# A change to a kernel

A Trainium2 kernel in raw Bass. Each change is traced through the code before it is run; then its result is given, and at the end why.

## The inputs

From the reference program:

~~~python
D_MODEL = 1024
BATCH = 1
SEQ = 2048
DEPTH = 1
D_MIX = D_MODEL
D_RET = D_MIX // 2
D_POOL = D_MIX - D_RET
RET_HEADS = 8
RET_HEAD_DIM = D_RET // RET_HEADS
RET_CHUNK = 128
ROPE_BASE = 10000.0
POOL_WINDOWS = (2, 4, 8, 16)
POOL_GROUPS = len(POOL_WINDOWS)
POOL_GROUP_DIM = D_POOL // POOL_GROUPS
D_IN_PROJ = 4 * D_RET + D_POOL
N_EXPERTS = 32
TOP_K = 4
D_EXPERT = D_MODEL
SWIGLU_LIMIT = 7.0
SWIGLU_ALPHA = 1.702
PLE_DIM = 256
NORM_EPS = 1e-5
GN_EPS = 1e-5
D_MIX_2 = D_MODEL
ATTN_WIDTH = D_MIX_2 // 2
SSM_WIDTH = D_MIX_2 - ATTN_WIDTH
QK_NOPE_DIM = 128
QK_ROPE_DIM = 64
V_HEAD_DIM = 128
N_ATTN_HEADS = ATTN_WIDTH // V_HEAD_DIM
Q_RANK = D_MODEL // 4
KV_RANK = D_MODEL // 8
ROPE_THETA = 10000.0
Q_BLOCK = 128
SSM_GROUP_CH = 16
SSM_GROUPS = SSM_WIDTH // SSM_GROUP_CH
SSM_STATE = 64
DT_MIN = 1e-3
DT_MAX = 1e-1
EPS = 1e-6
SPLITS = (Q_RANK, KV_RANK, QK_ROPE_DIM, ATTN_WIDTH, SSM_WIDTH, SSM_WIDTH)
D_IN = sum(SPLITS)
_drawn_inputs = setup_inputs
def setup_inputs(seed=0):
    out = dict(first_inputs(seed))
    for name, value in second_inputs(seed + 1).items():
        if name != "x":
            out[name + "_2"] = value
    return out
def setup_inputs(seed=0):
    import zlib
    import numpy as np
    out = dict(_drawn_inputs(seed))
    spreads = {}
    factors = {'expert_b_gate_up': 4.244,
     'expert_b_down': 3.424,
     'norm_ple_w': 37.163,
     's5_lam_re_2': 200.0,
     'b_glu_2': 8.0,
     's5_lam_im_2': 30.176,
     's5_log_dt_2': 31.552,
     's5_b_re_2': 41.736,
     's5_b_im_2': 42.016,
     's5_c_re_2': 41.368,
     's5_c_im_2': 41.968}
    for name, (base, spread) in spreads.items():
        noise = np.random.default_rng([zlib.crc32(name.encode()), seed]).standard_normal(out[name].shape)
        drawn = base * np.exp(spread * noise) if base else spread * noise
        out[name] = __import__('jax').numpy.asarray(drawn.astype(out[name].dtype))
    for name, factor in factors.items():
        out[name] = (out[name] * factor).astype(out[name].dtype)
    return out
~~~

## The kernel

This version passes the check below. Parts that the changes do not touch are left out, as marked.

~~~python
from contextlib import ExitStack
import math
import numpy as np
import concourse.bass as bass
from concourse import mybir
F32 = mybir.dt.float32
I32 = mybir.dt.int32
U32 = mybir.dt.uint32
ALU = mybir.AluOpType
ACT = mybir.ActivationFunctionType
AX = mybir.AxisListType.X
P = 128
SEQ, D = 2048, 1024
TILES = SEQ // P
KD = D // P
BANK = 512
# ... lines 17 to 20 left out
PROJ = 4 * D_RET + 512
LOG_GAMMA = [math.log1p(-(2.0 ** (-5 - h))) for h in range(HEADS)]
NORM_EPS, GN_EPS = 1e-5, 1e-5
ROPE_HALF = 32
# ... lines 25 to 30 left out
E, TOPK, CAP = 32, 4, SEQ
# ... lines 32 to 37 left out
        self.eng, self.sem, self.base, self.n = eng, sem, 0, 0
    def start(self, base):
        self.base, self.n = base, 0
    def link(self, ins):
        self.n += 1
        ins.then_inc(self.sem, 1)
        self.eng.wait_ge(self.sem, self.base + self.n)
# ... lines 45 to 67 left out
def rsqrt(dve, ch, y, x, t, done=None):
# ... lines 69 to 89 left out
OUT_FIRST, OUT_LAST = 8, 16
# ... lines 91 to 94 left out
def mixer_phase(nc, I, S):
    with ExitStack() as ctx:
        sb = lambda name, shape, dt=F32: ctx.enter_context(nc.sbuf_tensor(name, shape, dt))
# ... lines 98 to 100 left out
        stage = sb("mixer_stage", [P, 5 * 1024])
        slots = [stage[:, n * 1024:(n + 1) * 1024] for n in range(SLOTS_IN)]
        HW = PROJ // 2
        raw_in = [stage[:, n * HW:(n + 1) * HW] for n in range(4)]
# ... lines 105 to 122 left out
        before = sb("before", [P, P])
# ... lines 124 to 135 left out
        sin = sb("sin", [P, TILES, ROPE_HALF])
        cos = sb("cos", [P, TILES, ROPE_HALF])
# ... lines 138 to 151 left out
        turns = rope_a
# ... lines 153 to 157 left out
        ang = sT[:, 4:8, :].rearrange("p a (t f) -> p (a t) f", f=ROPE_HALF)
# ... lines 159 to 184 left out
        TR = pb("TR", 2 * BANK)
# ... lines 186 to 199 left out
        ctx.enter_context(nc.allow_non_contiguous_dma(reason="small vectors, a word per partition"))
# ... lines 201 to 342 left out
            def body(t):
                pool.wait_ge(s["pos_done"], t + 1)
                pool.sem_inc(s["slots_seen"], 1)
                for k in range(TOPK):
                    pool.indirect_dma_start(
                        S["tok_list"], bass.IndirectOffsetOnAxis(ap=pos_cur[:, k:k + 1], axis=0),
                        tok_cur[:, :], None).then_inc(s["scattered"], 16)
# ... lines 350 to 650 left out
        def _(pe):
# ... lines 652 to 684 left out
            def project_out(part, n, half, c, skipped):
                out, first, j = TR[:, n * BANK:(n + 1) * BANK], 4 * (1 - part), OUT_FIRST + 4 * part + 2 * n
# ... lines 687 to 821 left out
STAGES = 5
# ... lines 823 to 826 left out
KP = 2
# ... lines 828 to 830 left out
def split_product(pe, out, high, low, short, w_high, w_low, ks, first, last):
    for k in ks:
        pe.matmul(out, high(k), w_high(k), start=(k == first), stop=False)
# ... lines 834 to 837 left out
def gate_rows(w_lo):
    return w_lo[:, 0:GU_CHUNKS, :, :].rearrange("p c k n -> p (c k n)").bitcast(F32).rearrange("p (k n) -> p k n", n=D)
def expert_phase(nc, I, S):
    with ExitStack() as ctx:
        sb = lambda name, shape, dt=F32: ctx.enter_context(nc.sbuf_tensor(name, shape, dt))
        pb = lambda name, w: ctx.enter_context(nc.psum_tensor(name, [P, w], F32))
# ... lines 844 to 850 stand in the diff
        ids = sb("ids", [P, 1], I32)
        rows = sb("rows", [P, D])
        x_hl = sb("x_hl", [P, KD, 2, P], F32R)
        x_hi, x_lo = (x_hl[:, :, n, :] for n in range(2))
        x_bf = sb("x_bf", [P, KD, P], BF16)
# ... lines 856 to 860 left out
        gate, up = (pre[:, :].rearrange("p (j two) -> p j two", two=2)[:, :, n] for n in range(2))
# ... lines 862 to 871 left out
        st_in = [sem(f"st_in{b}") for b in range(STAGES)]
        bg_in = [s[f"bg_in{c}"] for c in range(GU_CHUNKS)]
        ctx.enter_context(nc.allow_non_contiguous_dma(reason="a tile's token numbers, a word per partition"))
        s.update({f"st_in{b}": x for b, x in enumerate(st_in)})
        ctx.callback(clear_semaphores, nc, dict(s))
        s.update({n: S["keep"].enter_context(nc.semaphore(n)) for n in ("ids_in", "rows_in")})
# ... lines 878 to 881 left out
        def experts(eng, first, mid, last):
# ... lines 883 to 893 left out
            eng.sem_inc(s["tables_seen"], 1)
# ... lines 895 to 908 left out
        def _(sp):
            def load(m, e):
                c, ks, staged = place(m)
                name, col = ("expert_w_gate_up", c) if c < GU_CHUNKS else ("expert_w_down", c - GU_CHUNKS)
                w = I[name][0, bass.ds(e, 1), ks.start * P:ks.stop * P, col * BANK:(col + 1) * BANK].squeeze(0)
                sp.dma_start(staged, w.rearrange("(k p) n -> p k n", p=P)).then_inc(st_in[m % STAGES], 16)
            e = read(sp, "order", 0, E - 1)
            for m in range(N_UNITS):
                if m >= STAGES:
                    sp.wait_ge(s["lo_done"], m - STAGES + 1)
                load(m, e)
            with sp.Fori(1, E) as i:
                e = read(sp, "order", i, E - 1)
                for m in range(N_UNITS):
                    sp.wait_ge(s["lo_done"], i * N_UNITS + (m - STAGES + 1))
                    load(m, e)
            for k in range(KD):
# ... lines 926 to 931 stand in the diff
            make_identity(pool, ch, ident[:, :], s["ident_ready"])
            pool.wait_ge(S["scattered"], 16 * TOPK * TILES)
            pool.sem_inc(s["ids_seen"], 1)
            def gather(slot, g, n):
# ... lines 936 to 939 left out
                pool.sem_inc(s["rows_free"], 1)
                pool.wait_ge(s["ids_in"], g * 32 + 32)
                pool.sem_inc(s["ids_seen"], 1)
# ... lines 943 to 945 left out
                pool.sem_inc(s["ids_free"], 1)
# ... lines 947 to 950 left out
            def first(i, g):
# ... lines 952 to 959 left out
        def _(act):
# ... lines 961 to 969 left out
            def high(e, m):
                c, ks, staged = place(m)
                act.wait_ge(st_in[m % STAGES], (e * (N_UNITS // STAGES) + (m // STAGES + 1)) * 16)
                act.activation(w_hi[:, c, ks, :], staged, ACT.Copy).then_inc(s["hi_done"], 1)
            def tanh_of(g, c, n=P):
# ... lines 975 to 977 left out
                act.activation(act_of(c)[0:n], gate[0:n], ACT.Tanh, scale=ALPHA / 2).then_inc(s["tanh_ready"], 1)
# ... lines 979 to 994 left out
            def first(i, g):
# ... lines 996 to 1064 left out
            act.sem_inc(s["y_stored"], 16)
# ... lines 1066 to 1076 left out
            act.sem_inc(s["y_seen"], 1)
        @block.vector
        def _(dve):
            ch = Chain(dve, s["dve_chain"])
            dve.sem_inc(s["gu_taken"], 1)
            dve.sem_inc(s["y_taken"], 1)
            def low(e, m):
                c, ks, staged = place(m)
                dve.wait_ge(s["hi_done"], e * N_UNITS + (m + 1))
                dve.tensor_tensor(w_lo[:, c, ks, :], staged, w_hi[:, c, ks, :], ALU.subtract).then_inc(s["lo_done"], 1)
            def x_low(g):
                dve.wait_ge(s["x_hi_ready"], g + 1)
                dve.tensor_tensor(x_lo[:, :, :], TX[:, :].rearrange("p (k c) -> p k c", c=P), x_hi[:, :, :],
                                  ALU.subtract).then_inc(s["x_ready"], 1)
            def a_low(g, n, rows=P):
                ks = A_PARTS[n]
                dve.wait_ge(s["a_hi_ready"], g * 3 + (n + 1))
                dve.scalar_tensor_tensor(a_hl[:, ks, 1, 0:rows], turned(ks)[:, :, 0:rows], 0.5, a_hl[:, ks, 0, P - rows:P],
                                         ALU.mult, ALU.subtract).then_inc(s["a_ready"], 1)
            def gates(e, g, c, n=P):
# ... lines 1097 to 1108 left out
                dve.tensor_scalar(gate[0:n], gate[0:n], LIMIT, None, ALU.min).then_inc(s["gate_ready"], 1)
# ... lines 1110 to 1118 left out
                    dve.sem_inc(s["dve_chain"], EXPERT_LINKS - ch.n)
# ... lines 1120 to 1126 left out
            def first(i, g):
# ... lines 1128 to 1173 left out
            def tables():
# ... lines 1175 to 1194 left out
                dve.sem_inc(s["tables_ready"], 1)
# ... lines 1196 to 1199 left out
            shape = [P, TILES * TOPK, E]
# ... lines 1201 to 1219 left out
            def last(e, g, n):
                if n is None:
                    for c, work in enumerate((row_starts, experts_of_rows, rows_of_pairs)):
                        gates(e, g, c)
                        dve.sem_inc(s["low_free"], 1)
# ... lines 1225 to 1229 left out
                    dve.sem_inc(s["low_free"], 1)
# ... lines 1231 to 1271 left out
        def _(pe):
# ... lines 1273 to 1349 left out
            pe.sem_inc(s["xT_ps"], 1)
            pe.wait_ge(s["ident_ready"], 1)
            transpose_rows(0)
            experts(pe, lambda i, g: tile(i, g, new=True), lambda i, t, g: tile(i, g, HALF), lambda i, g, after: tile(i, g))
EXPERT_LINKS = 4 * GU_CHUNKS + 1
PLE = 256
Q_RANK, KV_RANK, ROPE_D, ATTN_W, SSM_W = 256, 128, 64, 512, 512
Z_COLS = Q_RANK + KV_RANK + ROPE_D + ATTN_W + 2 * SSM_W
Z_KV, Z_KR, Z_GA = Q_RANK, Q_RANK + KV_RANK, Q_RANK + KV_RANK + ROPE_D
# ... lines 1359 to 1364 stand in the diff
    ch.link(dve.tensor_scalar(total, total, 1.0 / count, eps, ALU.mult, ALU.add))
    rsqrt(dve, ch, y, total, t, done)
INV_RMS_LINKS = 12
def combine_phase(nc, I, S):
    with ExitStack() as ctx:
        sb = lambda name, shape, dt=F32: ctx.enter_context(nc.sbuf_tensor(name, shape, dt))
        pb = lambda name, w: ctx.enter_context(nc.psum_tensor(name, [P, w], F32))
        sem = lambda name: ctx.enter_context(nc.semaphore(name))
        w_gate = gate_rows(S["w_lo_gate"])
        w_ple = sb("w_ple", [P, PLE // P, D])
        w_hi = sb("w_in2_hi", [P, KD, Z_COLS], F32R)
        w_lo = sb("w_in2_lo", [P, KD, Z_COLS], BF16)
        gain_ple = sb("gain_ple", [P, KD])
        gain_pre = sb("gain_pre", [P, KD])
        gain_final = sb("gain_final", [P, D])
        ident = sb("ident3", [P, P])
        slots = [sb(f"slots{u}", [P, TOPK], I32) for u in range(2)]
        y_rows = S["w_lo_gate"][:, GU_CHUNKS:, :, :].rearrange("p c k n -> p (c k n)").bitcast(F32).rearrange("p (k n) -> p k n", n=D)
        h = sb("h", [P, 2, D])
        p_sb = sb("p_sb", [P, 2, PLE])
        hT = sb("hT", [P, KD, P])
        pT = sb("pT", [P, PLE // P, P])
# ... lines 1387 to 1427 stand in the diff
        @block.sync
        def _(sp):
            def load(t, par):
                sp.dma_start(h[:, par, :], h_t[bass.ds(t, 1)].squeeze(0)).then_inc(s["h_loaded"], 16)
                sp.dma_start(p_sb[:, par, :], p_t[bass.ds(t, 1)].squeeze(0)).then_inc(s["h_loaded"], 16)
            def store(t, par, has_next):
                sp.wait_ge(s["x2_done"], t + 1)
                sp.dma_start(x2_t[bass.ds(t, 1)].squeeze(0), h[:, par, :]).then_inc(s["x2_stored"], 16)
                if has_next:
                    sp.wait_ge(s["sumsq_2"], t + 1)
                    sp.wait_ge(s["x2T_ps"], t + 1)
                    sp.wait_ge(s["x2_stored"], t * 16 + 16)
                    load(t + 2, par)
                sp.wait_ge(s["z_sb"], (t + 1) * len(Z_CHUNKS))
                sp.wait_ge(s["z_normed"], t + 1)
                if not is_step(t, 0):
                    sp.wait_ge(s["z_stored"], t * 16)
                sp.dma_start(z_t[bass.ds(t, 1)].squeeze(0), z_sb[:, par, :]).then_inc(s["z_stored"], 16)
            load(0, 0)
            sp.dma_start(gain_ple[:, :], I["norm_ple_w"][0].rearrange("(k p) -> p k", p=P)).then_inc(s["gain_ple_in"], 16)
            sp.dma_start(gain_pre[:, :], I["pre_norm_g_2"][0].rearrange("(k p) -> p k", p=P)).then_inc(s["gains"], 16)
            sp.dma_start(gain_final[:, :], I["final_norm_w"].partition_broadcast(P)).then_inc(s["gains"], 16)
            for k in range(PLE // P):
# ... lines 1451 to 1461 stand in the diff
            for r, name in enumerate(("s5_b_re_2", "s5_b_im_2")):
                for d in range(2):
                    src = I[name][0, d].rearrange("(q g) p h -> q (g p) h", g=2).rearrange("q r h -> r q h")
                    sp.dma_start(b_raw[:, r, d * QS:(d + 1) * QS, :], src).then_inc(s["b_in"], 16)
            for t in (0, 1):
                store(t, t, True)
            with sp.Fori(1, TILES // 2 - 1) as i:
# ... lines 1469 to 1472 left out
            sp.wait_ge(s["x2_stored"], 16 * TILES)
            sp.wait_ge(s["z_stored"], 16 * TILES)
        @block.gpsimd
        def _(pool):
            ch = Chain(pool, s["pool_chain"])
            make_identity(pool, ch, ident[:, :], s["ident_ready"])
            def gather(t, par, has_prev):
                if has_prev:
                    pool.wait_ge(s["y_used"], t)
                    pool.sem_inc(s["y_seen"], 1)
                ch.link(pool.tensor_copy(slots[par][:, :], S["pos"][:, bass.ds(t * TOPK, TOPK)]))
                pool.sem_inc(s["y_seen"], 1)
# ... lines 1485 to 1488 left out
                pool.sem_inc(s["y_seen"], 1)
            gather(0, 0, False)
            gather(1, 1, True)
            base = ch.n
            with pool.Fori(1, TILES // 2) as i:
# ... lines 1494 to 1510 stand in the diff
                act.wait_ge(s["h2_done"], t + 1)
                act.activation(squares[:, :], h[:, par, :], ACT.Square, accum_out=ss_h[:, :]).then_inc(s["sumsq_h"], 1)
            def copy_hT(t):
                act.wait_ge(s["hT_ps"], t + 1)
                act.activation(hT[:, 0:4, :], TR[:, 0:BANK], ACT.Copy)
                act.activation(hT[:, 4:8, :], TR[:, BANK:], ACT.Copy).then_inc(s["hT_sb"], 1)
            def copy_pT(t):
                act.wait_ge(s["pT_ps"], t + 1)
                act.activation(pT[:, :, :], PP[:, 0:PLE], ACT.Copy).then_inc(s["pT_sb"], 1)
# ... lines 1520 to 1526 left out
            def gate(t):
                act.wait_ge(s["g_ps"], t + 1)
                act.wait_ge(s["rstd_h_ready"], t + 1)
                act.activation(tanh[:, 0:BANK], G[:, 0:BANK], ACT.Tanh, scale=rstd_h[:, :])
                act.activation(tanh[:, BANK:], G[:, BANK:], ACT.Tanh, scale=rstd_h[:, :]).then_inc(s["tanh_done"], 1)
# ... lines 1532 to 1537 left out
            def copy_z(t, par, n, has_prev):
                lo, hi = Z_CHUNKS[n]
                act.wait_ge(s["z_ps"], t * len(Z_CHUNKS) + (n + 1))
                if n == 0:
                    act.wait_ge(s["rstd_2_ready"], t + 1)
                    if has_prev:
                        act.wait_ge(s["z_stored"], t * 16 - 16)
                act.activation(z_sb[:, par, lo:hi], Z[n % 2][:, 0:hi - lo], ACT.Copy,
                               scale=rstd_2[:, par:par + 1]).then_inc(s["z_sb"], 1)
            def square_z(t, par):
                act.wait_ge(s["z_sb"], t * len(Z_CHUNKS) + 1)
                if not is_step(t, 0):
                    act.wait_ge(s["z_normed"], t)
                act.activation(squares[:, 0:Z_KV], z_sb[:, par, 0:Z_KV], ACT.Square, accum_out=ss_z[:, 0:1])
                act.activation(squares[:, Z_KV:Z_KR], z_sb[:, par, Z_KV:Z_KR], ACT.Square, accum_out=ss_z[:, 1:2]).then_inc(s["sumsq_z"], 1)
            def high_weights(halves):
                for n in halves:
                    act.wait_ge(s[f"proj_in{n % 4}"], 16 * (n // 4 + 1))
                    act.activation(half_of(w_hi, n), raw_in[n % 4], ACT.Copy,
                                   scale=gain_pre[:, n // 2:n // 2 + 1]).then_inc(s["proj_hi"], 1)
            def body(t, par, has_this, has_next, has_prev):
                if not is_step(t, 0):
                    copy_x2T(t - 1)
                if has_this:
                    gate(t)
                    square_3(t, par)
                if not is_step(t, 0):
                    copy_z(t - 1, 1 - par, 0, has_prev)
                if has_this:
                    square_2(t, par)
                if not is_step(t, 0):
                    act.wait_ge(s["sumsq_2"], t + (1 if has_this else 0))
                    square_z(t - 1, 1 - par)
                    copy_z(t - 1, 1 - par, 1, has_prev)
                    if has_next:
                        act.wait_ge(s["sumsq_z"], t)
                        square_h(t + 1, 1 - par)
                    copy_z(t - 1, 1 - par, 2, has_prev)
# ... lines 1576 to 1598 stand in the diff
            high_weights((11, 12))
            square_2(0, 0)
            copy_pT(1)
            high_weights(range(13, 16))
            body(1, 1, True, True, False)
            body(2, 0, True, True, False)
            with act.Fori(1, TILES // 2 - 2) as i:
# ... lines 1606 to 1612 left out
        def _(dve):
            ch = Chain(dve, s["dve_chain"])
            def low_x2(t):
                dve.wait_ge(s["x2T_ps"], t + 1)
                for n in range(2):
                    dve.wait_ge(s["x2_hi_ready"], t * 2 + (n + 1))
                    dve.tensor_tensor(x2_lo[:, 4 * n:4 * n + 4, :], TR[:, n * BANK:(n + 1) * BANK].rearrange("p (k c) -> p k c", k=4),
                                      x2_hi[:, 4 * n:4 * n + 4, :], ALU.subtract).then_inc(s["x2T_sb"], 1)
            def add_rows(t, par):
                dve.wait_ge(s["y_in"], t * (16 * TOPK) + 16 * TOPK)
                dve.wait_ge(s["h_loaded"], t * 32 + 32)
# ... lines 1624 to 1629 left out
                dve.sem_inc(s["y_used"], 1)
                dve.sem_inc(s["h2_done"], 1)
# ... lines 1632 to 1635 left out
            def finish(t, par, has_prev, meanwhile=((), ())):
# ... lines 1637 to 1648 left out
                if has_prev:
                    dve.wait_ge(s["z_sb"], (t - 1) * len(Z_CHUNKS))
# ... lines 1651 to 1654 left out
            def norm_z(t, par):
                dve.wait_ge(s["sumsq_z"], t + 1)
# ... lines 1657 to 1659 left out
                dve.tensor_scalar(z_sb[:, par, 0:Z_KV], z_sb[:, par, 0:Z_KV], rstd_z[:, 0:1], None, ALU.mult)
                dve.tensor_scalar(z_sb[:, par, Z_KV:Z_KR], z_sb[:, par, Z_KV:Z_KR], rstd_z[:, 1:2], None,
                                  ALU.mult).then_inc(s["z_normed"], 1)
            def low_weights(halves):
                for n in halves:
                    dve.wait_ge(s["proj_hi"], n + 1)
                    dve.scalar_tensor_tensor(half_of(w_lo, n), raw_in[n % 4], gain_pre[:, n // 2:n // 2 + 1], half_of(w_hi, n),
                                             ALU.mult, ALU.subtract).then_inc(s["proj_lo"], 1)
            dve.wait_ge(s["gain_ple_in"], 16)
# ... lines 1669 to 1677 stand in the diff
            low_weights((8, 9))
            finish(0, 0, False, ((10,), (11,)))
            scale_of(1)
            low_weights(range(12, 16))
            base = ch.n
            low_x2(0)
            finish(1, 1, False)
# ... lines 1685 to 1690 stand in the diff
                    low_x2(i * 2 + (u - 1))
                    finish(i * 2 + u, u, True)
                    combine(i * 2 + (u + 1), 1 - u)
                    norm_z(i * 2 + (u - 1), 1 - u)
                assert ch.n == per, ch.n
            tt = lambda out, a, b, op: dve.tensor_tensor(out, a, b, op)
            def steps():
                im = par_[:, 1, :]
                dve.wait_ge(s["raw_sb"], 1)
                dve.tensor_scalar(lre, par_[:, 0, :], -1e-4, None, ALU.min)
                ch.link(dve.tensor_copy(dt, par_[:, 2, :]))
                exact_exp(dve, ch, dt, num, t5, den)
                tt(mag, lre, dt, ALU.mult)
                ch.link(tt(ang, im, dt, ALU.mult))
                reduce_angles(dve, ch, ang, turns)
                dve.sem_inc(s["ang_ready"], 1)
                exact_exp(dve, ch, mag, num, t5, den)
                tt(den, lre, lre, ALU.mult)
                ch.link(tt(t5, im, im, ALU.mult))
                ch.link(tt(den, den, t5, ALU.add))
                ch.link(dve.reciprocal(den, den))
            def powers():
                im = par_[:, 1, :]
                dve.wait_ge(s["sines"], 1)
# ... lines 1715 to 1728 left out
                for n in (1, 2, 4):
                    shape = [P, n, 2, DQ]
                    a = pw[:, 1:1 + n, :, :]
                    by = [pw[:, n, r, :].unsqueeze(1).unsqueeze(1).to_broadcast(shape) for r in range(2)]
                    tt(pw_t[0][:, 0:n, :, :], a, by[0], ALU.mult)
                    ch.link(tt(pw_t[1][:, 0:n, :, :], a[:, :, ::-1, :], by[1], ALU.mult))
                    out = pw[:, 1 + n:1 + 2 * n, :, :]
                    tt(out[:, :, 0, :], pw_t[0][:, 0:n, 0, :], pw_t[1][:, 0:n, 0, :], ALU.subtract)
                    ch.link(tt(out[:, :, 1, :], pw_t[0][:, 0:n, 1, :], pw_t[1][:, 0:n, 1, :], ALU.add))
                for r in range(2):
                    dve.tensor_copy(lr2[:, r, :], pw[:, T, 0, :])
                dve.tensor_copy(li2[:, 0, :], pw[:, T, 1, :])
                dve.tensor_scalar(li2[:, 1, :], pw[:, T, 1, :], -1.0, None, ALU.mult)
            def inputs_map():
                dve.wait_ge(s["b_in"], 64)
                f = [fac[:, r, :].unsqueeze(2).to_broadcast([P, DQ, GC]) for r in range(2)]
                for r, op in ((0, ALU.subtract), (1, ALU.add)):
# ... lines 1746 to 1780 stand in the diff
            def turn(t, par):
                pe.wait_ge(s["h2_done"], t + 1)
                for k in range(KD):
# ... lines 1784 to 1790 stand in the diff
                mm.then_inc(s["pT_ps"], 1)
            def turn_raw():
                pe.wait_ge(s["raw_ready"], 1)
                for n in range(3):
                    mm = pe.transpose(PP[:, BANK + n * DQ:BANK + (n + 1) * DQ], raw[:, n, :], ident[0:DQ, 0:DQ])
                mm.then_inc(s["raw_ps"], 1)
            def gate(t):
                pe.wait_ge(s["hT_sb"], t + 1)
                if not is_step(t, 0):
                    pe.wait_ge(s["tanh_done"], t)
                for n in range(2):
                    if is_step(t, 1) and n == 1:
                        turn_p(1, 1)
                    for k in range(KD):
                        if is_step(t, 0) and n == 0:
                            pe.wait_ge(s["gate_scaled"], k + 1)
                        mm = pe.matmul(G[:, n * BANK:(n + 1) * BANK], hT[:, k, :], w_gate[:, k, n * BANK:(n + 1) * BANK],
                                       start=(k == 0), stop=(k == KD - 1))
                mm.then_inc(s["g_ps"], 1)
            def small_product(t):
# ... lines 1811 to 1817 stand in the diff
                        mm = pe.matmul(PP[:, n * BANK:(n + 1) * BANK], pT[:, k, :], w_ple[:, k, n * BANK:(n + 1) * BANK],
                                       start=(k == 0), stop=(k == PLE // P - 1))
                mm.then_inc(s["pp_ps"], 1)
            def body(t, par, has_prev, has_this, has_next):
                if has_this and not is_step(t, 1):
                    gate(t)
                pe.wait_ge(s["x2_done"], t)
                for k in range(KD):
                    mm = pe.transpose(TR[:, k * P:(k + 1) * P], h[:, 1 - par, k * P:(k + 1) * P], ident[:, :])
                mm.then_inc(s["x2T_ps"], 1)
                if has_this:
                    small_product(t)
                pe.wait_ge(s["x2T_sb"], t * 3)
                if is_step(t, 1):
                    pe.wait_ge(s["proj_lo"], 2 * KD)
                for n, (lo, hi) in enumerate(Z_CHUNKS):
# ... lines 1834 to 1856 stand in the diff
A_HEADS, NOPE, VD = 4, 128, 128
QH = NOPE + ROPE_D
A_SCALE = QH ** -0.5
Z_ATTN = Z_GA
QUADS = TILES // 4
RANK = KV_RANK
GS, GC, NS = 32, 16, 64
QS = GS // 2
DQ = 2 * QS
T = 8
CHUNKS = SEQ // T
CT = CHUNKS // P
SLOTS = T + 1
# ... lines 1870 to 1893 left out
def state_tables(S):
# ... lines 1895 to 1898 left out
    lr2, li2, pw, b_bar = views
# ... lines 1900 to 1910 left out
def states_phase(nc, I, S):
    with ExitStack() as ctx:
        sb = lambda name, shape, dt=F32: ctx.enter_context(nc.sbuf_tensor(name, shape, dt))
        sem = lambda name: ctx.enter_context(nc.semaphore(name))
        X, pw, b_bar, A1 = (S[n] for n in ("X", "pw", "b_bar", "A1"))
# ... lines 1916 to 1932 left out
        cos, sin = S["cos"], S["sin"]
# ... lines 1934 to 1937 left out
        turns = per_state[:, 0:TILES * ROPE_HALF].rearrange("p (t f) -> p t f", f=ROPE_HALF)
# ... lines 1939 to 1947 left out
        ctx.enter_context(nc.allow_non_contiguous_dma(reason="small parameter tables"))
# ... lines 1949 to 1958 left out
        def out_tables(dve, ch, d, part):
            qs = slice(d * QS + part * part_g, d * QS + (part + 1) * part_g)
            shape = [P, part_g, SLOTS, GC]
# ... lines 1962 to 1973 left out
        def _(sp):
# ... lines 1975 to 1985 left out
            sp.dma_start(S["g_aside"][:, 0:QS], G[:, 0:QS, :, :]).then_inc(s["g_put"], 16)
            sp.wait_ge(s["G_ready"], 2)
            sp.dma_start(S["g_aside"][:, QS:], G[:, QS:, :, :]).then_inc(s["g_put"], 16)
            sp.wait_ge(s["s_act"], DQ)
# ... lines 1990 to 2008 left out
        def _(act):
# ... lines 2010 to 2016 left out
            act.activation(cos[:, :, :], cos[:, :, :], ACT.Sin, scale=0.5).then_inc(s["sines"], 1)
# ... lines 2018 to 2040 left out
            for n in range(16):
                act.wait_ge(s["w_ps"], n + 1)
                d, first = n // 8, n % 8 // 2 * 8 + n % 2
# ... lines 2044 to 2050 left out
        def _(dve):
            ch = Chain(dve, s["dve_chain"])
            tt = lambda out, a, b, op: dve.tensor_tensor(out, a, b, op)
            for n in range(16):
                if n == 4:
# ... lines 2056 to 2058 left out
                    shape = [P, TILES, ROPE_HALF]
# ... lines 2060 to 2145 left out
def attention_phase(nc, I, S):
    with ExitStack() as ctx:
        sb = lambda name, shape, dt=F32: ctx.enter_context(nc.sbuf_tensor(name, shape, dt))
# ... lines 2149 to 2171 left out
        cos, sin = S["cos"], S["sin"]
# ... lines 2173 to 2202 left out
        ctx.enter_context(nc.allow_non_contiguous_dma(reason="gains, a word per partition"))
# ... lines 2204 to 2325 left out
            def body(t, par, has_prev, has_next):
                for h in range(A_HEADS):
                    u = t * A_HEADS + h
                    if h == 0 and has_prev:
                        latent_out(t - 1)
                    for j in range(2):
                        act.wait_ge(s["pt_ps"], u * 4 + (j + 1))
                        act.activation(probsT[:, j, :], PT[j][:, :], ACT.Copy).then_inc(s["pt_act"], 1)
                    if h == 2 and has_next:
                        copy_qr(t + 1, 1 - par)
                    if h < A_HEADS - 1:
                        exps(u + 1, par, h + 1)
                    elif has_next:
                        exps(u + 1, 1 - par, 0)
                    if h == 0 and has_next:
                        copy_qn(t + 1, 1 - par)
# ... lines 2342 to 2349 left out
        def _(dve):
# ... lines 2351 to 2373 left out
            def rope_q(t):
                dve.wait_ge(s["qr_ps"], t + 1)
                q = Q[:, 0:A_HEADS * ROPE_D].rearrange("p (h two f) -> p h two f", h=A_HEADS, two=2)
                shape = [P, A_HEADS, ROPE_HALF]
# ... lines 2378 to 2399 left out
            def body(t, par, has_prev, has_next, reused):
                for h in range(A_HEADS):
                    u = t * A_HEADS + h
                    if h < A_HEADS - 1 or has_next:
                        maxima(u + 1, (h + 1) % A_HEADS)
                    if h == 0 and has_prev:
                        normed(t - 1, 1 - par, reused)
                    if h == 2 and has_next:
                        low_qr(t + 1, 1 - par)
                    for j in (2, 3):
                        dve.wait_ge(s["pt_ps"], u * 4 + (j + 1))
                        dve.tensor_copy(probsT[:, j, :], PT[j % 2][:, :]).then_inc(s["pt_dve"], 1)
                    if h == 0 and has_next:
                        low_qn(t + 1, 1 - par)
                    if h == 1 and has_next:
                        rope_q(t + 1)
# ... lines 2416 to 2546 left out
def outputs_phase(nc, I, S):
    with ExitStack() as ctx:
        sb = lambda name, shape, dt=F32: ctx.enter_context(nc.sbuf_tensor(name, shape, dt))
        sem = lambda name: ctx.enter_context(nc.semaphore(name))
        X = S["X"]
# ... lines 2552 to 2562 left out
        ctx.enter_context(nc.allow_non_contiguous_dma(reason="a part of the groups' tables"))
# ... lines 2564 to 2572 left out
        def _(sp):
            for k, (a, b) in enumerate(OUT_PARTS):
                for d in range(2):
                    qs = slice(d * QS + a, d * QS + b)
# ... lines 2577 to 2650 left out
def output_phase(nc, I, S):
    with ExitStack() as ctx:
        sb = lambda name, shape, dt=F32: ctx.enter_context(nc.sbuf_tensor(name, shape, dt))
# ... lines 2654 to 2696 left out
        ctx.enter_context(nc.allow_non_contiguous_dma(reason="gains, a word per partition"))
# ... lines 2698 to 2720 left out
            def body(t, par):
                sp.wait_ge(s["gelu_ready"], t + 1)
                load_y(t + 2, par)
                if t > 2:
                    store(t - 3, 1 - par)
                    sp.wait_ge(s["x_loaded"], t * 16 - 16)
                    load_x(t - 1, 1 - par)
                sp.wait_ge(s["silu_ready"], t + 1)
                load_g(t + 2, par)
                sp.wait_ge(s["cat_ready"], t + 1)
                load_a(t + 2, par)
# ... lines 2732 to 2764 left out
        def _(act):
# ... lines 2766 to 2781 left out
            def high_weights():
                act.wait_ge(s["out_in"], 16 * KD)
                act.wait_ge(s["gains"], 64)
                for k in range(KD):
                    act.activation(outw(w_hi)[:, k, :], outw(w_in)[:, k, :], ACT.Copy,
                                   scale=gain_out[:, k:k + 1]).then_inc(s["w_high"], 1)
# ... lines 2788 to 2834 left out
        def _(dve):
# ... lines 2836 to 2850 left out
            def low_gelu(t):
                dve.wait_ge(s["g_hi_ready"], t + 1)
                dve.scalar_tensor_tensor(g_lo[:, :, :], TG[:, :].rearrange("p (k c) -> p k c", k=KS), 0.5, g_hi[:, :, :],
                                         ALU.mult, ALU.subtract).then_inc(s["gT_sb"], 1)
            def low_cat(t):
                for n, part in enumerate(HALVINGS):
                    dve.wait_ge(s["c_hi_ready"], t * 2 + (n + 1))
                    dve.scalar_tensor_tensor(c_lo[:, 4 * n:4 * n + 4, :], TC[:, n * BANK:(n + 1) * BANK].rearrange("p (k c) -> p k c", k=4),
                                             part, c_hi[:, 4 * n:4 * n + 4, :], ALU.mult, ALU.subtract).then_inc(s["cT_sb"], 1)
# ... lines 2860 to 2891 left out
            def low_weights():
                for k in range(KD):
                    dve.wait_ge(s["w_high"], k + 2)
                    dve.scalar_tensor_tensor(outw(w_lo)[:, k, :], outw(w_in)[:, k, :], gain_out[:, k:k + 1], outw(w_hi)[:, k, :],
                                             ALU.mult, ALU.subtract).then_inc(s["w_low"], 1)
            def body(t, par, has_prev, has_two, has_three, has_next, reused):
                low_gelu(t)
                if has_prev:
                    low_cat(t - 1)
                if has_three:
                    add_x(t - 3, 1 - par, reused)
                bias(t)
                if has_next:
                    gelu_in(t + 1, 1 - par)
                unit(t)
                if has_next:
                    gelu_out(t + 1, 1 - par)
                gates(t, par)
                join(t, par, has_prev, has_two)
                if is_step(t, 0):
                    low_weights()
            gelu_in(0, 0)
            gelu_out(0, 0)
            dve.wait_ge(s["gains"], 64)
            dve.wait_ge(s["w_high"], 1)
            dve.tensor_tensor(glu(w_lo), glu(w_in), glu(w_hi), ALU.subtract).then_inc(s["w_low"], 1)
# ... lines 2918 to 2920 left out
            base = ch.n
# ... lines 2922 to 2936 left out
        def _(pe):
            pe.wait_ge(s["ident_ready"], 1)
# ... lines 2939 to 2977 left out
def two_blocks(nc, I, out):
    with ExitStack() as ctx:
        sb = lambda name, shape, dt: ctx.enter_context(nc.sbuf_tensor(name, shape, dt))
        dram = lambda name, shape, dt=F32: nc.dram_tensor(name, shape, dt, kind="Internal").ap()
        S = {
# ... lines 2983 to 2992 left out
            "scattered": ctx.enter_context(nc.semaphore("scattered")),
# ... lines 2994 to 2996 left out
            "y": dram("expert_rows", [Y_ROWS, D]),
            "w_in_lo": dram("w_in_lo", [2 * PROJ // BANK, P, 4 * BANK], BF16),
            "w_out_rows": dram("w_out_rows", [4, P, 2 * BANK]),
            "x2": dram("x2", [SEQ, D]),
            "z": dram("z", [SEQ, Z_COLS]),
# ... lines 3002 to 3004 left out
            "g_aside": dram("g_aside", [P, DQ, 2, SLOTS * GC]),
            "lags": dram("lags", [GC, GS, LAGS]),
            "toep": dram("toep", [P, GS, P]),
            "out": out[0],
        }
        mixer_phase(nc, I, S)
# ... lines 3011 to 3021 stand in the diff
                held = lambda name, shape: latents.enter_context(nc.sbuf_tensor(name, shape, F32))
                S.update({"probs": held("probs", [P, 2, SEQ]), "cos": held("cos4", [P, TILES, ROPE_HALF]),
                          "sin": held("sin4", [P, TILES, ROPE_HALF])})
                states_phase(nc, I, S)
# ... lines 3026 to 3043 left out
~~~

## The check

Each version is built for the chip and then run in the instruction-level simulator with its race detector on. The run must end, and the outputs must be finite and agree with the reference within bounds. A version can fail by a data race, a semaphore race, a deadlock, NaN or inf, wrong values, a read of memory that it has not written, or a refusal by the build. The simulator fills memory that was never written with NaN and refuses most reads of bytes that still belong to an earlier tile.

## Change 1, to the kernel above

~~~diff
--- before.py
+++ after.py
@@ -844,7 +844,7 @@
         sem = lambda name: ctx.enter_context(nc.semaphore(name))
         w_hi = sb("w_hi", [P, CHUNKS_W, KD, BANK], F32R)
         w_lo = S["w_lo_gate"]
-        stage = sb("stage", [P, STAGES, KP, BANK])
+        stage = S["stage"]
         b_gu = sb("b_gu", [P, 2 * FF])
         b_d = sb("b_d", [P, D])
         ident = sb("ident2", [P, P])
@@ -926,6 +926,8 @@
                 if k % 2 == 0:
                     sp.wait_ge(s["low_free"], k // 2 + 1)
                 sp.dma_start(gate_rows(S["w_lo_gate"])[:, k, :], I["ple_gate_w"][0, k * P:(k + 1) * P, :]).then_inc(S[f"gate_in{k}"], 16)
+            for n in range(4):
+                sp.dma_start(raw_half(S["stage"], n), half_of_map(I, n)).then_inc(S[f"proj_in{n}"], 16)
         @block.gpsimd
         def _(pool):
             ch = Chain(pool, s["pool_chain"])
@@ -1359,6 +1361,13 @@
 Z_U, Z_GS = Z_GA + ATTN_W, Z_GA + ATTN_W + SSM_W
 Z_CHUNKS = [(c, min(c + BANK, Z_COLS)) for c in range(0, Z_COLS, BANK)]
 EPS = 1e-6
+HALF_Z = Z_COLS // 2
+def on_stage(stage, first, count):
+    return stage[:, :, :, :].rearrange("p b k n -> p (b k n)")[:, first:first + count]
+def raw_half(stage, n):
+    return on_stage(stage, n % 4 * HALF_Z, HALF_Z)
+def half_of_map(I, n):
+    return I["w_in_2"][0, n // 2 * P:(n // 2 + 1) * P, n % 2 * HALF_Z:n % 2 * HALF_Z + HALF_Z]
 def is_step(t, n):
     return isinstance(t, int) and t == n
 def inv_rms(dve, ch, y, total, t, count, eps, done=None):
@@ -1387,41 +1396,40 @@
         x2_hi = sb("x2_hi", [P, KD, P], F32R)
         x2_lo = sb("x2_lo", [P, KD, P], F32R)
         x2_bf = sb("x2_bf", [P, KD, P], BF16)
-        tanh = sb("tanh3", [P, D])
-        z_sb = sb("z_sb", [P, 2, Z_COLS])
+        z_sb = on_stage(S["stage"], 0, 2 * Z_COLS).rearrange("p (u c) -> p u c", u=2)
+        tanh = on_stage(S["stage"], 2 * Z_COLS, D)
+        par_ = on_stage(S["stage"], 2 * Z_COLS + D, 3 * DQ).rearrange("p (n q) -> p n q", n=3)
         squares = sb("squares3", [P, D], mybir.dt.bfloat16)
         ss_h, ss_3, ss_2, rstd_h, rstd_3, nt = (sb(n, [P, 1]) for n in ("ss_h", "ss_3", "ss_2", "rstd_h", "rstd_3", "nt"))
         rstd_2 = sb("rstd_2", [P, 2])
         ss_z, rstd_z, nt_z = (sb(n, [P, 2]) for n in ("ss_z", "rstd_z", "nt_z"))
-        raw = sb("raw5", [DQ, 3, P])
+        scratch = sb("raw5", [P, 3 * P])
+        raw = scratch[0:DQ, :].rearrange("q (n p) -> q n p", n=3)
         logdt = sb("logdt5", [DQ, 2])
         b_raw = sb("b_raw5", [P, 2, DQ, GC])
         lr2, li2, pw, b_bar, A1 = (S[n] for n in ("lr2", "li2", "pw", "b_bar", "A1"))
         work = S["beside"][:, TABLE_WORDS:]
         cut = lambda at, n: work[:, at * DQ:(at + n) * DQ].rearrange("p (n q) -> p n q", n=n)
-        par_, fac = cut(10, 3), cut(13, 2)
-        lre, dt, mag, ang, turns, sin, cos, den, num, t5 = [cut(n, 1)[:, 0, :] for n in range(10)]
+        fac = cut(13, 2)
+        lre, dt, mag, ang, turns, sin, cos, den, num, t5 = [scratch[:, n * DQ:(n + 1) * DQ] for n in range(10)]
         pw_t = [cut(15 + 8 * n, 8).rearrange("p (n r) q -> p n r q", r=2) for n in range(2)]
         b_t = [cut(31 + GC * n, GC).rearrange("p h q -> p (h q)").rearrange("p (q h) -> p q h", q=DQ) for n in range(2)]
         EIGHT = QS // 2
-        FOUR = QS // 4
-        tmp_p = [b_raw[:, n, :, :].rearrange("p (s q) h -> p q s h", q=FOUR) for n in range(2)]
         tmp_a = [work[:, n * EIGHT * P:(n + 1) * EIGHT * P].rearrange("p (q s h) -> p q s h", q=EIGHT, s=T) for n in range(2)]
         TR = pb("TR3", 2 * BANK)
         G = pb("G3", 2 * BANK)
         PP = pb("PP3", 2 * BANK)
         Z = [pb("Z0", BANK), pb("Z1", BANK)]
-        HW = Z_COLS // 2
-        raw_in = [z_sb[:, n // 2, n % 2 * HW:n % 2 * HW + HW] for n in range(4)]
-        half_of = lambda w, n: w[:, n // 2, n % 2 * HW:n % 2 * HW + HW]
-        names = [f"proj_in{n}" for n in range(4)] + """gain_ple_in gains ple_in ident_ready gate_scaled proj_hi proj_lo y_seen y_used h_loaded h2_done hT_ps hT_sb pT_ps
+        raw_in = [raw_half(S["stage"], n) for n in range(4)]
+        half_of = lambda w, n: w[:, n // 2, n % 2 * HALF_Z:n % 2 * HALF_Z + HALF_Z]
+        names = """gain_ple_in gains ple_in ident_ready gate_scaled proj_hi proj_lo y_seen y_used h_loaded h2_done hT_ps hT_sb pT_ps
             pT_sb sumsq_h rstd_h_ready g_ps tanh_done pp_ps h3_done sumsq_3 x2_done sumsq_2 rstd_2_ready x2T_ps x2_hi_ready x2T_sb
-            z_ps z_sb x2_stored z_stored dve_chain pool_chain params b_in raw_ready raw_ps raw_sb ang_ready sines sumsq_z z_normed
-            map_ready""".split()
+            z_ps z_sb x2_stored z_stored dve_chain pool_chain params b_in raw_ready raw_ps raw_sb ang_ready sines sumsq_z z_normed""".split()
         s = {n: sem("c_" + n) for n in names}
         ctx.enter_context(nc.allow_non_contiguous_dma(reason="gains, a word per partition"))
         ctx.callback(clear_semaphores, nc, dict(s))
         s.update({n: S["keep"].enter_context(nc.semaphore(n)) for n in ('y_in',)})
+        s.update({f"proj_in{n}": S[f"proj_in{n}"] for n in range(4)})
         block = ctx.enter_context(nc.Block())
         tiles = lambda ap: ap.rearrange("(t p) d -> t p d", p=P)
         h_t, x2_t, z_t, p_t = tiles(S["h1"]), tiles(S["x2"]), tiles(S["z"]), tiles(I["p"][0, 0])
@@ -1451,11 +1459,9 @@
                 sp.dma_start(w_ple[:, k, :], I["ple_proj_w"][0, k * P:(k + 1) * P, :]).then_inc(s["ple_in"], 16)
             sp.wait_ge(s["h_loaded"], 32)
             load(1, 1)
-            for n in range(2 * KD):
-                if n > 3:
-                    sp.wait_ge(s["proj_lo"], n - 3)
-                k, cols = n // 2, slice(n % 2 * HW, n % 2 * HW + HW)
-                sp.dma_start(raw_in[n % 4], I["w_in_2"][0, k * P:(k + 1) * P, cols]).then_inc(s[f"proj_in{n % 4}"], 16)
+            for n in range(4, 2 * KD):
+                sp.wait_ge(s["proj_lo"], n - 3)
+                sp.dma_start(raw_in[n % 4], half_of_map(I, n)).then_inc(s[f"proj_in{n % 4}"], 16)
             for n, name in enumerate(("s5_lam_re_2", "s5_lam_im_2")):
                 sp.dma_start(raw[:, n, :], I[name][0].rearrange("d (q g) p -> (d q) (g p)", g=2)).then_inc(s["params"], 16)
             sp.dma_start(logdt[:, :], I["s5_log_dt_2"][0].rearrange("d (q g) -> (d q) g", g=2)).then_inc(s["params"], 16)
@@ -1494,17 +1500,6 @@
                 ch.start(i * 2 + (base - 2))
                 for u in range(2):
                     gather(i * 2 + u, u, True)
-            ch.start(TILES + base - 2)
-            pool.wait_ge(s["map_ready"], 1)
-            shape = [P, FOUR, T, GC]
-            for q in range(DQ - EIGHT, DQ, FOUR):
-                qs = slice(q, q + FOUR)
-                p = [pw[:, 0:T, i, qs].rearrange("p s q -> p q s").unsqueeze(3).to_broadcast(shape) for i in range(2)]
-                b = [b_bar[:, i, qs, :].unsqueeze(2).to_broadcast(shape) for i in range(2)]
-                for r, op in ((0, ALU.subtract), (1, ALU.add)):
-                    pool.tensor_tensor(tmp_p[0], b[r], p[0], ALU.mult)
-                    ch.link(pool.tensor_tensor(tmp_p[1], b[1 - r], p[1], ALU.mult))
-                    ch.link(pool.tensor_tensor(A1[:, qs, r, :].rearrange("p q (s h) -> p q s h", h=GC), tmp_p[0], tmp_p[1], op))
         @block.scalar
         def _(act):
             def square_h(t, par):
@@ -1576,23 +1571,22 @@
                     if has_next:
                         copy_hT(t + 1)
                         copy_pT(t + 1)
-                        if is_step(t, TILES - 2):
+                        if is_step(t, TILES - 3):
                             act.wait_ge(s["raw_ps"], 1)
                             act.activation(par_[:, :, :], PP[:, BANK:BANK + 3 * DQ], ACT.Copy).then_inc(s["raw_sb"], 1)
                     copy_z(t - 1, 1 - par, 3, has_prev)
-                    if is_step(t, TILES - 2):
+                    if is_step(t, TILES - 3):
                         act.wait_ge(s["ang_ready"], 1)
                         act.activation(sin, ang, ACT.Sin)
                         act.activation(cos, ang, ACT.Sin, scale=0.5).then_inc(s["sines"], 1)
             act.wait_ge(s["gains"], 32)
-            high_weights((0, 1))
+            high_weights(range(4))
+            copy_pT(0)
             copy_hT(0)
-            high_weights((2, 3))
             square_h(0, 0)
-            copy_pT(0)
             high_weights(range(4, 9))
+            gate(0)
             square_h(1, 1)
-            gate(0)
             copy_hT(1)
             high_weights((9, 10))
             square_3(0, 0)
@@ -1669,9 +1663,10 @@
             for k in range(KD):
                 dve.wait_ge(S[f"gate_in{k}"], 16)
                 dve.tensor_scalar(w_gate[:, k, :], w_gate[:, k, :], gain_ple[:, k:k + 1], None, ALU.mult).then_inc(s["gate_scaled"], 1)
+            dve.wait_ge(s["gains"], 32)
+            low_weights(range(4))
             add_rows(0, 0)
-            dve.wait_ge(s["gains"], 32)
-            low_weights(range(5))
+            low_weights((4,))
             scale_of(0)
             low_weights((5, 6, 7))
             add_rows(1, 1)
@@ -1685,6 +1680,9 @@
             combine(2, 0)
             norm_z(0, 0)
             per = (ch.n - base) * 2
+            dve.wait_ge(s["params"], 48)
+            dve.tensor_copy(raw[:, 2, :].rearrange("q (g p) -> q g p", g=2),
+                            logdt[:, :].unsqueeze(2).to_broadcast([DQ, 2, NS])).then_inc(s["raw_ready"], 1)
             with dve.Fori(1, TILES // 2 - 1) as i:
                 ch.start(i * per + (base - per // 2))
                 for u in range(2):
@@ -1746,35 +1744,34 @@
                     tt(b_t[0][:, :, :], f[0], b_raw[:, r, :, :], ALU.mult)
                     ch.link(tt(b_t[1][:, :, :], f[1], b_raw[:, 1 - r, :, :], ALU.mult))
                     ch.link(tt(b_bar[:, r, :, :], b_t[0][:, :, :], b_t[1][:, :, :], op))
-                dve.sem_inc(s["map_ready"], 1)
             def into_states(eighths):
-                shape = [P, EIGHT, T, GC]
                 for n in eighths:
-                    d, r, qs = n // 4, n % 2, slice(n // 2 * EIGHT, (n // 2 + 1) * EIGHT)
+                    d, r = n // 4, n % 2
+                    qs, shape = slice(n // 2 * EIGHT, (n // 2 + 1) * EIGHT), [P, EIGHT, T, GC]
                     by = pw[:, 0:T, :, qs] if d else pw[:, T - 1::-1, :, qs]
                     p = [by[:, :, i, :].rearrange("p s q -> p q s").unsqueeze(3).to_broadcast(shape) for i in range(2)]
                     b = [b_bar[:, i, qs, :].unsqueeze(2).to_broadcast(shape) for i in range(2)]
                     tt(tmp_a[0], b[r], p[0], ALU.mult)
                     ch.link(tt(tmp_a[1], b[1 - r], p[1], ALU.mult))
                     ch.link(tt(A1[:, qs, r, :].rearrange("p q (s h) -> p q s h", h=GC), tmp_a[0], tmp_a[1], ALU.add if r else ALU.subtract))
-            dve.wait_ge(s["params"], 48)
-            dve.tensor_copy(raw[:, 2, :].rearrange("q (g p) -> q g p", g=2),
-                            logdt[:, :].unsqueeze(2).to_broadcast([DQ, 2, NS])).then_inc(s["raw_ready"], 1)
             ch.start(base + per // 2 + per * (TILES // 2 - 2))
+            steps()
             low_x2(TILES - 3)
             finish(TILES - 2, 0, True)
             combine(TILES - 1, 1)
             norm_z(TILES - 3, 1)
-            steps()
+            powers()
+            inputs_map()
+            dve.wait_ge(s["g_ps"], TILES)
+            into_states(range(0, 1))
             low_x2(TILES - 2)
             finish(TILES - 1, 1, True)
-            powers()
-            inputs_map()
+            into_states(range(1, 3))
             norm_z(TILES - 2, 0)
             low_x2(TILES - 1)
-            into_states(range(0, 3))
+            into_states(range(3, 6))
             norm_z(TILES - 1, 1)
-            into_states(range(3, 6))
+            into_states(range(6, 8))
         @block.tensor
         def _(pe):
             pe.wait_ge(s["ident_ready"], 1)
@@ -1784,7 +1781,9 @@
                     mm = pe.transpose(TR[:, k * P:(k + 1) * P], h[:, par, k * P:(k + 1) * P], ident[:, :])
                 mm.then_inc(s["hT_ps"], 1)
             def turn_p(t, par):
-                if not is_step(t, 0):
+                if is_step(t, 0):
+                    pe.wait_ge(s["h_loaded"], 32)
+                else:
                     pe.wait_ge(s["h3_done"], t)
                 for k in range(PLE // P):
                     mm = pe.transpose(PP[:, k * P:(k + 1) * P], p_sb[:, par, k * P:(k + 1) * P], ident[:, :])
@@ -1811,7 +1810,7 @@
                 pe.wait_ge(s["pT_sb"], t + 1)
                 if is_step(t, 0):
                     pe.wait_ge(s["ple_in"], 16 * (PLE // P))
-                if is_step(t, TILES - 1):
+                if is_step(t, TILES - 2):
                     pe.wait_ge(s["raw_sb"], 1)
                 for n in range(2):
                     for k in range(PLE // P):
@@ -1834,23 +1833,25 @@
                     if n == len(Z_CHUNKS) - 1 and has_next:
                         turn(t + 1, 1 - par)
                         turn_p(t + 1, 1 - par)
-                        if is_step(t, TILES - 2):
+                        if is_step(t, TILES - 3):
                             turn_raw()
                     if has_prev or n > 1:
                         pe.wait_ge(s["z_sb"], (t - 1) * len(Z_CHUNKS) + (n - 1))
                     split_product(pe, Z[n % 2][:, 0:hi - lo], lambda k: x2_hi[:, k, :], lambda k: x2_lo[:, k, :],
                                   lambda k: x2_bf[:, k, :], lambda k: w_hi[:, k, lo:hi], lambda k: w_lo[:, k, lo:hi],
                                   range(KD), 0, KD - 1).then_inc(s["z_ps"], 1)
+            turn_p(0, 0)
+            small_product(0)
             turn(0, 0)
-            turn_p(0, 0)
             gate(0)
             turn(1, 1)
-            small_product(0)
             gate(1)
             body(1, 1, False, True, True)
-            with pe.Fori(1, TILES // 2 - 1) as i:
+            with pe.Fori(1, TILES // 2 - 2) as i:
                 body(i * 2, 0, True, True, True)
                 body(i * 2 + 1, 1, True, True, True)
+            body(TILES - 4, 0, True, True, True)
+            body(TILES - 3, 1, True, True, True)
             body(TILES - 2, 0, True, True, True)
             body(TILES - 1, 1, True, True, False)
             body(TILES, 0, True, False, False)
@@ -3011,11 +3012,14 @@
         with ExitStack() as joined:
             S["w_lo_gate"] = joined.enter_context(nc.sbuf_tensor("w_lo_gate", [P, CHUNKS_W, KD, BANK], BF16))
             S.update({f"gate_in{k}": ctx.enter_context(nc.semaphore(f"gate_in{k}")) for k in range(KD)})
+            S.update({f"proj_in{n}": ctx.enter_context(nc.semaphore(f"proj_in{n}")) for n in range(4)})
             words = S["w_lo_gate"][:, :, :, :].rearrange("p c k n -> p (c k n)").bitcast(F32)
             S["shared"], S["beside"] = words[:, 0:DQ * 2 * P], words[:, DQ * 2 * P:]
             S.update(state_tables(S))
-            expert_phase(nc, I, S)
-            combine_phase(nc, I, S)
+            with ExitStack() as staged:
+                S["stage"] = staged.enter_context(nc.sbuf_tensor("stage", [P, STAGES, KP, BANK], F32))
+                expert_phase(nc, I, S)
+                combine_phase(nc, I, S)
             S.update({n: ctx.enter_context(nc.semaphore(n)) for n in ("w_q_in", "w_kv_in", "gains_in", "z_keys_in", "z_queries_in", "lags_stored")})
             S["X"] = joined.enter_context(nc.sbuf_tensor("X", [P, CHUNKS + 1, 2, DQ], F32))
             with ExitStack() as latents:
~~~

### Trace

1. The hunks, in order.
 - Expert phase: `stage` becomes `S["stage"]`. sp adds four DMAs into it on `proj_in0..3`.
 - Helpers `on_stage`, `raw_half`, `half_of_map`, `HALF_Z` are added.
 - Combine buffers: `z_sb`, `tanh`, `par_` move into the stage. Ten work vectors move to `scratch`, which shares bytes with `raw`. `tmp_p`, `FOUR`, `HW` and `map_ready` go, and `proj_in` is shared between the phases.
 - sp: projection loads start at n=4.
 - gpsimd: its quarter of A1 is removed.
 - act: raw step moves to TILES-3, start-up is reordered.
 - dve: start-up reordered, raw copy before the loop, tail reordered, `into_states` covers 0..7.
 - PE: `turn_p(0)` and `small_product(0)` go first, raw turn at TILES-3, loop shortened.
 - Top level: `proj_in` semaphores and the `staged` stack.

2. Stage layout. The stage holds 5·2·512 = 5120 words. Z_COLS = 256+128+64+512+1024 = 1984 and HALF_Z = 992. `z_sb` takes 0..3968, `tanh` 3968..4992, `par_` 4992..5088, so all of it fits. `raw_half` n starts at 992n, the bytes of `z_sb` half n, as in the old `raw_in`. The four early loads miss `tanh` and `par_`.

3. Space in the combine phase, bytes per partition: w_lo_gate 49152, w_ple 8192, w_hi 63488, w_lo 31744, gains 64+4096, ident 512, slots 32, h 8192, p_sb 2048, hT 4096, pT 1024, x2_hi and x2_lo 8192, x2_bf 2048, squares 2048, small ones 64, raw5 1536, b_raw 4096, stage 20480. The sum is 211104. The Trainium skill's SBUF page gives about 208 KiB usable, 212992 bytes. Growth is 20480 − 15872 − 4096 = 512 bytes. About 1.8 KB remains for the persistent tensors and padding. `pos` needs 256; the other persistent declarations are left out, so this stays a small risk. The expert phase has the same total as before.

4. Are the early DMAs ordered after the last stage reads? sp has waited `low_free` up to 4 (k=6). dve issues those increments in `last`, after the gates of the final tile. Each `low` waits `hi_done`, so act's read precedes dve's read, and act had waited `st_in`, so the old DMA writes landed. The final tile's gates consume PE products that come after the last expert's first tile, whose down products need the lows. Chained waits in `gates` come after the lows. The body of `first` is left out, but weights are converted for a new tile (`tile(i, g, new=True)`). Nothing printed contradicts the order.

5. `proj_in` counts. The expert phase gives 16 each. act waits 16·(n//4+1): 16 for n=0..3, 32 for n=4..7, up to 64. Load n waits `proj_lo` n−3, so at most one load per semaphore is in flight. `dict(s)` is copied for clearing before `proj_in` is added in combine, and the expert phase's `s` never holds it, so no clear meets a DMA in flight.

6. Start-up, looking for a cycle.
 - act: high 0–3 need `gains` and the early loads. Then `copy_pT(0)` needs PE's `turn_p(0)`, which waits `h_loaded` 32. sp issues `load(1,1)` only after seeing 32, so 32 means both tile-0 loads. PE `small_product(0)` needs `pT_sb` and `ple_in`, then `turn(0)` needs `h2_done` 1.
 - dve: lows 0–3, `add_rows(0)`, low 4 (needs high 4, after `copy_hT(0)` and `square_h(0)`, both fed by `h2_done` 1). Load 8 waits `proj_lo` 5 = low 4, so high 8 runs.
 - act `gate(0)` needs `g_ps` 1 and `rstd_h_ready` 1; `scale_of(0)` needs only `sumsq_h` 1. Then `square_h(1)` needs `add_rows(1)`, after low 7. High 9 needs load 9 (`proj_lo` 6), high 10 needs `proj_lo` 7.
 - dve low 9 needs high 9, behind `copy_hT(1)`; PE turns tile 1 right after `gate(0)`. `finish(0)` has `pp_ps` and `tanh_done`.
 No cycle.

7. Does the early `small_product(0)` lose data? PP[0:256] holds the transposes until `pT_sb`, which it waits. The next PP write is `turn_p(1,1)`, which waits `h3_done` 1. `copy_pT(1)` overwrites `pT` only after `pT_ps` 2, behind `small_product(0)` on PE. With `gate(0)` before `square_h(1)`, `scale_of(1)` rewrites `rstd_h` only after act's reads.

8. Raw parameters. sp issues the params after load 15, which needs `proj_lo` 12; dve has done lows to 15 before waiting `params` 48. PE's loop `Fori(1, 6)` covers 2..11, then 12 and 13 are static, so `is_step(13, TILES-3)` can be true. act's `Fori(1, 6)` follows static bodies 1 and 2; two bodies a trip give 3..12, leaving 13 static, though those lines are left out. PE body 13: `turn_p(14)` waits `h3_done` 14, so dve has finished PP of tile 13 before `turn_raw` writes PP bank 1. act copies bank 1 and signals `raw_sb`; `small_product(14)` waits it. `copy_pT(14)` reads the other bank meanwhile.

9. `steps()` before `low_x2(13)`: can it hang? It waits `raw_sb` from act body 13, which needs `combine(14)`, `finish(13)` and `low_x2(12)`, all in the dve loop's last trip (i=6, u=1). act then waits `ang_ready`, after `copy_z(12, 3)`, which depends on PE alone. The wait closes. The chain base after the loop is base + per/2 + 6·per, equal to the loop's end, and `steps` continues from it.

10. Do the new vectors collide with anything? `scratch` is overwritten after `raw_sb`, which follows PE's reads of `raw`. Ten vectors use 320 of 384 words. `beside` holds `y_rows`, still read by `combine(15)`; `steps` now touches only `scratch` and `par_`, the reason for the move. `powers` writes `pw` and `fac` in `beside` after `combine(15)` on dve, and no gather follows tile 15. `den`, `sin` and `cos` survive until `powers`, which waits `sines`.

11. A1 overlays `w_gate` (8192 words each). `into_states(0)` now comes before `finish(15)`. The line `dve.wait_ge(s["g_ps"], TILES)` waits for gate 15's matmuls. Can PE reach them? PE body 14 needs `x2T_sb` 42 (`low_x2(13)` done), `h2_done` 16 (`combine(15)` done), `h3_done` 15 (`finish(14)` done); its z copies need act body 14, whose `square_z(13)` waits `z_normed` 13, already given by `norm_z(12)`. The first item of body 15 is `gate(15)`, needing `hT_sb` 16 and `tanh_done` 15, both from act body 14. It closes.

12. Coverage. n=6,7 give qs 24..32, d=1, forward `pw[:, 0:T]`, subtract for r=0 and add for r=1: the removed gpsimd arithmetic. `tmp_a` takes 2048 of the 2368 work words after TABLE_WORDS (64+64+576+1024 = 1728) and reuses `fac` and `b_t` only after `inputs_map`'s chained end. `map_ready` lost both its increment and its only wait. The remaining norms and `low_x2(14)`, `(15)` wait on PE and act work that needs nothing later from dve.

13. Weighing. No fault is established. The riskiest new access is the early write of A1 over `w_gate`, closed by the `g_ps` wait; next is the early stage load, closed by `low_free`. The leftovers are the unseen persistent sizes and the left-out lines of the expert loop. The forecast is a pass.

Verdict before the run: it passes the check (chance of passing: 82 in 100).

### Result

The version passed the check. It also gave the right result on a Trainium2 chip.

## Why change 1 passed

A near version failed with a data race:

~~~text
RaceCondition: Single-core race (core 0)
READ(p_sb) without proper synchronization with prior op WRITE(p_sb) that updates c_h_loaded to 32, but this READ only waited on c_h_loaded >= 0. The prior op is SDMA packets on HWDGE queue of SP (qSPDynamicHW) engines 0,1,2,3,4,5,6,7,8,9,10,11,12,13,14,15 (#1244 on engine 0).
Prior Instruction I-13928 :  SP DMACopy out=[dt.float32@p_sb_set:[[512, 128], [1, 256]]] in=[dt.float32@in_p_dram_set:[[256, 128], [1, 256]]] queue=qSPDynamicHW mode=Copy oob_is_err=True cce_op=AluOpType.bypass single_packet=False ant_dge_precooked=True  update:S[c_h_loaded]+=16
[cut]
~~~

From that version to this one:

~~~diff
--- before.py
+++ after.py
@@ -1782,5 +1782,7 @@
                 mm.then_inc(s["hT_ps"], 1)
             def turn_p(t, par):
-                if not is_step(t, 0):
+                if is_step(t, 0):
+                    pe.wait_ge(s["h_loaded"], 32)
+                else:
                     pe.wait_ge(s["h3_done"], t)
                 for k in range(PLE // P):
~~~

The easiest break is the new start of the PE queue. Before the change, `turn(0, 0)` ran first. Its `pe.wait_ge(s["h2_done"], t + 1)` follows dve's `dve.wait_ge(s["h_loaded"], t * 32 + 32)` in `add_rows`, so the unguarded `turn_p(0, 0)` behind it read a `p_sb` that had already landed. Change 1 puts `turn_p(0, 0)` and `small_product(0)` ahead of `turn(0, 0)`, so that borrowed order is gone.

The new branch `pe.wait_ge(s["h_loaded"], 32)` replaces it. The value is exact. `load(0, 0)` starts two DMAs of 16 each on the semaphore, and sp starts `load(1, 1)` only after its own wait for 32. So 32 can only mean that both loads of tile 0 are complete, as the Trainium skill's DMA page says of the full increment.

The near version differs only in lacking that branch. Its message names READ(p_sb) against the SP DMACopy I-13928, which brings `c_h_loaded` to 32, while the read waited only on >= 0. The rule that an SBUF read must wait for the DMA's completion comes from the message and the DMA page.

The simulator pass and the correct chip result are separate observations. The near version on a chip is not run.

The trace in hindsight. The forecast was right. Step 6 decided it: PE `turn_p(0)` waits `h_loaded` 32, and 32 "means both tile-0 loads", which is the wait the near version lacks. The step used it while looking for a cycle, and step 13 ranked the A1 write over `w_gate` as riskiest instead, so the access that broke nearby was closed but not singled out. The recount agrees: 211104 bytes, 512 of growth, 42 for `x2T_sb`. Step 4 (order inside the expert loop), step 3 (persistent sizes) and part of step 8 (act's loop body) rested on left-out lines. The pass settles that this build fits and that the simulated run showed no race there.

To carry over. When a change moves the first use of a DMA-loaded buffer ahead of other work on an engine's queue, check whether that work carried the only wait for the load, and whether the wait added in its place has a value that only those loads can reach.
